# A change to a kernel

A Trainium2 kernel in Tile. Each change is traced through the code before it is run; then its result is given, and at the end why.

## The inputs

From the reference program:

~~~python
D_MODEL = 2048
BATCH = 1
SEQ = 512
DEPTH = 2
MEM_TOKENS = 256
EPS = 1e-6
ROPE_THETA = 10000.0
Q_BLOCK = 128
MLA_HEADS = D_MODEL // 256
QK_NOPE_DIM = 128
QK_ROPE_DIM = 64
QK_HEAD_DIM = QK_NOPE_DIM + QK_ROPE_DIM
V_HEAD_DIM = 128
Q_LORA_RANK = D_MODEL // 4
KV_LORA_RANK = D_MODEL // 8
MLA_WIDTH = MLA_HEADS * V_HEAD_DIM
CONV_WIDTH = D_MODEL // 4
CONV_K = 3
MEM_HEADS = 4
MEM_HEAD_DIM = D_MODEL // 16
MEM_WIDTH = MEM_HEADS * MEM_HEAD_DIM
MIX_WIDTH = MLA_WIDTH + CONV_WIDTH + MEM_WIDTH
IN_SPLITS = (Q_LORA_RANK, KV_LORA_RANK, QK_ROPE_DIM, CONV_WIDTH, CONV_WIDTH, CONV_WIDTH, MEM_WIDTH, MIX_WIDTH)
IN_COLS = Q_LORA_RANK + KV_LORA_RANK + QK_ROPE_DIM + 3 * CONV_WIDTH + MEM_WIDTH + MIX_WIDTH
kernel_name = "hybrid_mla_shortconv_memory_encoder"
_drawn_inputs = setup_inputs
def setup_inputs(seed: int = 0) -> dict:
    key = jax.random.key(seed)
    ks = jax.random.split(key, 16)
    f32 = jnp.float32
    def w(k, shape, fan_in):
        return jax.random.normal(k, shape, f32) * (fan_in ** -0.5)
    def gain(k, shape):
        return 1.0 + 0.02 * jax.random.normal(k, shape, f32)
    x = jax.random.normal(ks[0], (BATCH, SEQ, D_MODEL), f32)
    mem = jax.random.normal(ks[1], (BATCH, MEM_TOKENS, D_MODEL), f32)
    offset = jax.random.randint(ks[2], (BATCH, 1), 0, 4096, dtype=jnp.int32)
    positions = (offset + jnp.arange(SEQ, dtype=jnp.int32)[None, :]).astype(jnp.int32)
    return {
        "x": x,
        "mem": mem,
        "positions": positions,
        "pre_norm_g": gain(ks[3], (DEPTH, D_MODEL)),
        "w_in": w(ks[4], (DEPTH, D_MODEL, IN_COLS), D_MODEL),
        "q_norm_g": gain(ks[5], (DEPTH, Q_LORA_RANK)),
        "w_uq": w(ks[6], (DEPTH, Q_LORA_RANK, MLA_HEADS * QK_HEAD_DIM), Q_LORA_RANK),
        "kv_norm_g": gain(ks[7], (DEPTH, KV_LORA_RANK)),
        "w_ukv": w(ks[8], (DEPTH, KV_LORA_RANK, MLA_HEADS * (QK_NOPE_DIM + V_HEAD_DIM)), KV_LORA_RANK),
        "conv_w": w(ks[9], (DEPTH, CONV_K, CONV_WIDTH), CONV_K),
        "mem_norm_g": gain(ks[10], (DEPTH, D_MODEL)),
        "w_mk": w(ks[11], (DEPTH, D_MODEL, MEM_WIDTH), D_MODEL),
        "w_mv": w(ks[12], (DEPTH, D_MODEL, MEM_WIDTH), D_MODEL),
        "w_o": w(ks[13], (DEPTH, MIX_WIDTH, D_MODEL), MIX_WIDTH),
        "post_norm_g": gain(ks[14], (DEPTH, D_MODEL)),
    }
def setup_inputs(seed=0):
    import zlib
    import numpy as np
    out = dict(_drawn_inputs(seed))
    spreads = {}
    factors = {'q_norm_g': 8.0, 'kv_norm_g': 8.0, 'mem_norm_g': 8.0}
    for name, (base, spread) in spreads.items():
        noise = np.random.default_rng([zlib.crc32(name.encode()), seed]).standard_normal(out[name].shape)
        drawn = base * np.exp(spread * noise) if base else spread * noise
        out[name] = __import__('jax').numpy.asarray(drawn.astype(out[name].dtype))
    for name, factor in factors.items():
        out[name] = (out[name] * factor).astype(out[name].dtype)
    return out
~~~

## The kernel

This version passes the check below.

~~~python
import concourse.bass as bass
import concourse.tile as tile
from concourse import mybir
from concourse.masks import make_identity
F32 = mybir.dt.float32
F32R = mybir.dt.float32r
I32 = mybir.dt.int32
AF = mybir.ActivationFunctionType
ALU = mybir.AluOpType
AX = mybir.AxisListType
P = 128
D = 2048
S = 512
KT = D // P
NT = S // P
MT = 256
HEADS = 8
NOPE = 128
ROPE = 64
HALF = ROPE // 2
QR_ = 512
KVR = 256
EPS = 1e-6
O_Q, O_KV, O_PE = 0, 512, 768
O_GB, O_GC, O_XI, O_QM, O_G = 832, 1344, 1856, 2368, 2880
SC_MLA = 192 ** -0.5
SC_MEM = 128 ** -0.5
INV_FREQ = [
    1.0, 0.749894202, 0.562341332, 0.421696514, 0.316227764, 0.237137362, 0.177827939, 0.133352146,
    0.100000001, 0.0749894157, 0.0562341288, 0.0421696492, 0.0316227786, 0.0237137359, 0.0177827943,
    0.0133352149, 0.00999999978, 0.00749894232, 0.00562341325, 0.00421696482, 0.00316227786,
    0.00237137382, 0.00177827943, 0.00133352145, 0.00100000005, 0.000749894185, 0.000562341302,
    0.000421696488, 0.000316227786, 0.000237137385, 0.00017782794, 0.00013335215,
]
def inv_two_pi_parts(n, bits=12):
    from fractions import Fraction
    pi = Fraction(3141592653589793238462643383279502884197169399375105820974944592307816406286209, 10 ** 78)
    rest = 1 / (2 * pi)
    parts = []
    for _ in range(n):
        e = 0
        while rest * Fraction(2) ** e < 2 ** (bits - 1):
            e += 1
        m = int(rest * Fraction(2) ** e)
        part = Fraction(m) / Fraction(2) ** e
        parts.append(float(part))
        rest -= part
    return parts
MAGIC = 1.5 * 2.0 ** 23
TWO_PI = 6.283185307179586
PI_DOWN = 3.1415925
class Program:
    def __init__(self, nc, tc):
        self.nc = nc
        self.tc = tc
        self.steps = []
    def add(self, fn, descs=()):
        self.steps.append((list(descs), fn))
    def run(self, wraw, whi, wlo):
        nc = self.nc
        seq = [d for descs, _ in self.steps for d in descs]
        raws, outs = {}, {}
        state = {"dma": 0, "split": 0}
        def dma(upto):
            while state["dma"] < min(upto, len(seq)):
                c = state["dma"]
                t = wraw.tile([P, 1024], F32, tag="wr", name=f"wr{c}")
                off = 0
                for src in seq[c].srcs:
                    n = 1
                    for d in src.shape[1:]:
                        n *= d
                    dst = t[:, off:off + n]
                    if len(src.shape) == 3:
                        dst = dst.rearrange("p (a b) -> p a b", b=src.shape[2])
                    nc.sync.dma_start(dst, src)
                    off += n
                raws[c] = (t, off)
                state["dma"] += 1
        def split(upto):
            while state["split"] < min(upto, len(seq)):
                c = state["split"]
                dma(c + 1)
                t, n = raws.pop(c)
                if seq[c].alloc is None:
                    hi = whi.tile([P, 1024], F32R, tag="wh", name=f"wh{c}")
                    lo = wlo.tile([P, 1024], F32R, tag="wl", name=f"wl{c}")
                else:
                    hi, lo = seq[c].alloc(c)
                nc.scalar.copy(hi[:, :n], t[:, :n])
                nc.vector.tensor_tensor(lo[:, :n], t[:, :n], hi[:, :n].bitcast(F32), op=ALU.subtract)
                outs[c] = (hi, lo)
                state["split"] += 1
        c = 0
        for descs, fn in self.steps:
            args = []
            for k in range(len(descs)):
                split(c + 1)
                ahead = 1
                while c + ahead < len(seq) and (seq[c + ahead].early or ahead == 1):
                    ahead += 1
                dma(c + 2 + ahead - 1)
                split(c + ahead)
                args.append(outs.pop(c))
                c += 1
            fn(*args)
class Chunk:
    def __init__(self, *srcs, alloc=None, early=False):
        self.srcs = srcs
        self.alloc = alloc
        self.early = early
def encoder(tc, x, mem, positions, pre_norm_g, w_in, q_norm_g, w_uq, kv_norm_g, w_ukv, conv_w,
            mem_norm_g, w_mk, w_mv, w_o, post_norm_g, inv_freq, out):
    from contextlib import ExitStack
    nc = tc.nc
    depth = w_in.shape[0]
    pr = Program(nc, tc)
    es = ExitStack()
    def pool(name, bufs=1, **kw):
        return tc.tile_pool(name=name, bufs=bufs, reuse_waits="tile", **kw)
    const = es.enter_context(pool("const"))
    stat = es.enter_context(pool("stat", bufs=4))
    wraw = es.enter_context(pool("wraw", bufs=3))
    whi = es.enter_context(pool("whi", bufs=2))
    wlo = es.enter_context(pool("wlo", bufs=2))
    hpool = es.enter_context(pool("h"))
    big = es.enter_context(pool("big", bufs=4))
    mkv = es.enter_context(pool("mkv"))
    psA = es.enter_context(tc.tile_pool(name="psA", bufs=4, space=bass.MemoryType.PSUM))
    psS = es.enter_context(tc.tile_pool(name="psS", bufs=2, space=bass.MemoryType.PSUM))
    psM = es.enter_context(tc.tile_pool(name="psM", bufs=2, space=bass.MemoryType.PSUM))
    dram = es.enter_context(tc.tile_pool(name="dram", bufs=1, space=bass.MemoryType.DRAM))
    G = {}
    n_id, flip = [0], [0]
    def nm(s):
        n_id[0] += 1
        return f"{s}_{n_id[0]}"
    def add(*items):
        for o in items:
            if isinstance(o, tuple):
                pr.add(o[1], o[0])
            else:
                pr.add(o)
    def acc(w=512, dt=F32):
        return psA.tile([P, w], dt, tag="acc", name=nm("acc"))
    def psc(w=512, dt=F32):
        return psS.tile([P, w], dt, tag="sc", name=nm("sc"))
    def pms(w=512, dt=F32):
        return psM.tile([P, w], dt, tag="ms", name=nm("ms"))
    def ptr(dt=F32):
        flip[0] ^= 1
        return (pms if flip[0] else psc)(dt=dt)
    def small(w=1, tag="st"):
        return stat.tile([P, w], F32, tag=tag, name=nm("st"))
    def mm3(ps, a, b, first, last):
        (ah, al), (bh, bl) = a, b
        nc.tensor.matmul(ps, ah, bh, start=first, stop=False)
        nc.tensor.matmul(ps, ah, bl, start=False, stop=False)
        nc.tensor.matmul(ps, al, bh, start=False, stop=last)
    def split_to(hi, lo, src):
        nc.scalar.copy(hi, src)
        nc.vector.tensor_tensor(lo, src, hi.bitcast(F32), op=ALU.subtract)
    def rsqrt_mean(ssq, n, w=1):
        ms = small(w, "ms")
        nc.gpsimd.tensor_scalar(ms, ssq, 1.0 / n, EPS, op0=ALU.mult, op1=ALU.add)
        r = small(w, "r")
        nc.gpsimd.tensor_tensor(r, ms, G["mhalf"][:, :w], op=ALU.pow)
        return r
    def row(t, src):
        nc.scalar.dma_start(t, src.partition_broadcast(P))
    def setup():
        ident = const.tile([P, P], F32, name="ident")
        make_identity(nc, ident)
        identr = const.tile([P, P], F32R, name="identr")
        nc.vector.tensor_copy(identr, ident)
        mhalf = const.tile([P, 4], F32, name="mhalf")
        nc.gpsimd.memset(mhalf, -0.5)
        ones = const.tile([P, P], F32, name="ones")
        nc.gpsimd.memset(ones, 1.0)
        G.update(ident=ident, identr=identr, mhalf=mhalf, ones=ones)
    def tables():
        pool_ = G["ap"]
        n = NT * HALF
        scr = pool_.tile([P, 6, n], F32, tag="KH", name="ropescr")
        pi = const.tile([P, NT], I32, name="posi")
        with nc.allow_non_contiguous_dma("positions"):
            nc.scalar.dma_start(pi, positions.rearrange("o (t p) -> p (o t)", p=P))
        pf = const.tile([P, NT], F32, name="posf")
        nc.vector.tensor_copy(pf, pi)
        inv = const.tile([P, HALF], F32, name="inv")
        row(inv, inv_freq)
        ang, a2, q, f, tot, c = (scr[:, i, :] for i in range(6))
        for t in range(NT):
            nc.vector.tensor_scalar_mul(ang[:, t * HALF:(t + 1) * HALF], inv, pf[:, t:t + 1])
        a1 = pool_.tile([P, n], F32R, tag="KL", name="ra1")
        nc.vector.tensor_copy(a1, ang)
        nc.vector.tensor_tensor(a2, ang, a1.bitcast(F32), op=ALU.subtract)
        ti = pool_.tile([P, n], I32, tag="VH", name="rti")
        parts = inv_two_pi_parts(5)
        nc.vector.memset(tot, 0.0)
        terms = [(a, k) for k in range(4, -1, -1) for a in (a2, a1.bitcast(F32))]
        for a, k in terms:
            nc.vector.tensor_scalar_mul(ti, a, parts[k])
            nc.vector.scalar_tensor_tensor(f, a, parts[k], ti, op0=ALU.mult, op1=ALU.subtract)
            nc.vector.tensor_tensor(tot, tot, f, op=ALU.add)
        cos2 = const.tile([P, NT, 2, HALF], F32, name="cos2")
        sin2 = const.tile([P, NT, 2, HALF], F32, name="sin2")
        for shift, dst in ((0.0, None), (0.25, cos2)):
            src = tot
            if shift:
                nc.vector.tensor_scalar_add(q, tot, shift)
                src = q
            nc.vector.tensor_scalar(f, src, MAGIC, None, op0=ALU.add)
            nc.vector.tensor_scalar(f, f, MAGIC, None, op0=ALU.subtract)
            nc.vector.tensor_tensor(f, src, f, op=ALU.subtract)
            nc.vector.tensor_scalar_mul(f, f, TWO_PI)
            nc.vector.tensor_scalar(f, f, PI_DOWN, -PI_DOWN, op0=ALU.min, op1=ALU.max)
            nc.scalar.activation(c, f, AF.Sin)
            c3 = c.rearrange("p (t i) -> p t i", i=HALF)
            if dst is None:
                nc.vector.tensor_scalar_mul(sin2[:, :, 0, :], c3, -1.0)
                nc.vector.tensor_copy(sin2[:, :, 1, :], c3)
            else:
                nc.vector.tensor_copy(dst[:, :, 0, :], c3)
                nc.vector.tensor_copy(dst[:, :, 1, :], c3)
        G.update(cos2=cos2, sin2=sin2)
    def open_pool(key, name):
        def f():
            cm = pool(name)
            G[key + "_cm"] = cm
            G[key] = cm.__enter__()
        return f
    def close_pool(key):
        def f():
            G.pop(key + "_cm").__exit__(None, None, None)
            G.pop(key)
        return f
    def mem_begin():
        bp = G["bp"]
        G["mH"] = bp.tile([P, KT, MT], F32R, tag="mH", name=nm("mH"))
        G["mL"] = bp.tile([P, KT, MT], F32R, tag="mL", name=nm("mL"))
    def mem_chunk(l, c):
        def f():
            bp = G["bp"]
            cs = slice(c * 512, (c + 1) * 512)
            raw = bp.tile([P, 2, 512], F32, tag="x" if c % 2 else "hs", name=nm("mraw"), bufs=2)
            nc.scalar.dma_start(raw, mem[0].rearrange("(t p) c -> p t c", p=P)[:, :, cs])
            g = bp.tile([P, 512], F32, tag="mg", name=nm("mg"), bufs=2)
            row(g, mem_norm_g[l, cs])
            mg = bp.tile([P, 2, 512], F32, tag="g1" if c % 2 else "mn", name=nm("mn"))
            for t in range(2):
                nc.vector.tensor_tensor(mg[:, t, :], raw[:, t, :], g, op=ALU.mult)
            G[f"mraw{c}"] = (raw, mg)
        def b():
            raw = G[f"mraw{c}"][1]
            for q in range(2):
                ps = ptr()
                for j in range(2):
                    for t in range(2):
                        nc.tensor.transpose(ps[:, (2 * j + t) * P:(2 * j + t + 1) * P],
                                            raw[:, t, (2 * q + j) * P:(2 * q + j + 1) * P], G["ident"])
                kt = 4 * c + 2 * q
                split_to(G["mH"][:, kt:kt + 2, :], G["mL"][:, kt:kt + 2, :], ps.rearrange("p (j c) -> p j c", j=2))
        return f, b
    def mem_scale():
        mssq = const.tile([P, 2, 4], F32, name="mssq")
        for c in range(4):
            for t in range(2):
                nc.scalar.activation(psc(), G[f"mraw{c}"][0][:, t, :], AF.Square, accum_out=mssq[:, t, c:c + 1])
        ssq = const.tile([P, 2], F32, name="mssq2")
        nc.vector.tensor_reduce(ssq, mssq, axis=AX.X, op=ALU.add)
        ms = const.tile([P, 2], F32, name="mms")
        nc.gpsimd.tensor_scalar(ms, ssq, 1.0 / D, EPS, op0=ALU.mult, op1=ALU.add)
        rm = const.tile([P, 2], F32, name="rm")
        nc.gpsimd.tensor_tensor(rm, ms, G["mhalf"][:, :2], op=ALU.pow)
        rb = G["bp"].tile([P, 2, P], F32, tag="hs", name="rb", bufs=2)
        for t in range(2):
            nc.vector.tensor_scalar_mul(rb[:, t, :], G["ones"], rm[:, t:t + 1])
        G["rm"], G["rb"] = rm, rb
    def mem_scale_row():
        rrow = const.tile([P, MT], F32, name="rrow")
        ps = psc()
        for t in range(2):
            nc.tensor.matmul(ps[:, t * P:(t + 1) * P], G["rb"][:, t, :], G["ident"], start=True, stop=True)
        nc.scalar.copy(rrow, ps[:, :MT])
        G["rrow"] = rrow
    def pair_desc(w, col, kg, n=256):
        return Chunk(w[kg * 512:(kg + 1) * 512, col:col + n].rearrange("(a p) c -> p a c", p=P))
    def row_desc(w, col, kp, n=512, **kw):
        return Chunk(w[kp * 256:(kp + 1) * 256, col:col + n].rearrange("(a p) c -> p a c", p=P), **kw)
    def mem_proj(l):
        def kstep(pair, kg):
            def f(ch):
                hi, lo = (a.rearrange("p (j c) -> p j c", j=4) for a in ch)
                if kg == 0:
                    G[f"ma{pair}"] = [acc(), acc()]
                a = G[f"ma{pair}"]
                for i in range(2):
                    for j in range(4):
                        kt = 4 * kg + j
                        mm3(a[i][:, :MT],
                            (hi[:, j, i * P:(i + 1) * P], lo[:, j, i * P:(i + 1) * P]),
                            (G["mH"][:, kt, :], G["mL"][:, kt, :]), kt == 0, kt == KT - 1)
                if kg == 3:
                    if pair == 0:
                        G["mkf"] = mkv.tile([P, 4, MT], F32, tag="mkf", name=nm("mkf"))
                    for i in range(2):
                        nc.vector.tensor_tensor(G["mkf"][:, 2 * pair + i, :], a[i][:, :MT], G["rrow"], op=ALU.mult)
            return f
        def vstep(kp):
            def f(ch):
                hi, lo = (a.rearrange("p (j c) -> p j c", j=2) for a in ch)
                if kp == 0:
                    G["ma0"] = [acc(), acc()]
                a = G["ma0"]
                for t in range(2):
                    for j in range(2):
                        kt = 2 * kp + j
                        sl = slice(t * P, (t + 1) * P)
                        mm3(a[t], (G["mH"][:, kt, sl], G["mL"][:, kt, sl]),
                            (hi[:, j, :], lo[:, j, :]), kt == 0, kt == KT - 1)
                if kp == 7:
                    G["mvf"] = mkv.tile([P, 2, 512], F32, tag="mvf", name=nm("mvf"))
                    for t in range(2):
                        nc.scalar.activation(G["mvf"][:, t, :], a[t], AF.Copy, scale=G["rm"][:, t:t + 1])
            return f
        steps = []
        for kg in range(4):
            for pair in range(2):
                steps.append(([pair_desc(w_mk[l], pair * 256, kg)], kstep(pair, kg)))
        for kp in range(8):
            steps.append(([row_desc(w_mv[l], 0, kp)], vstep(kp)))
        return steps
    def alloc_h():
        G["h"] = [(hpool.tile([P, 4, S], F32R, tag=f"hH{g}", name=nm("hH")),
                   hpool.tile([P, 4, S], F32R, tag=f"hL{g}", name=nm("hL"))) for g in range(4)]
    def norm_tile(t, xt, l):
        bp = G["bp"]
        n = bp.tile([P, D], F32, tag="hs", name=nm("hs"), bufs=2)
        ssq = small()
        nc.scalar.activation(n, xt, AF.Square, accum_out=ssq)
        r = rsqrt_mean(ssq, D)
        nc.vector.scalar_tensor_tensor(n, xt, r, G["g1row"], op0=ALU.mult, op1=ALU.mult)
        return n
    def transpose_half(t, n, half):
        for q in (2 * half, 2 * half + 1):
            ps = ptr()
            for j in range(4):
                kt = 4 * q + j
                nc.tensor.transpose(ps[:, j * P:(j + 1) * P], n[:, kt * P:(kt + 1) * P], G["ident"])
            p3 = ps.rearrange("p (j c) -> p j c", j=4)
            split_to(G["h"][q][0][:, :, t * P:(t + 1) * P], G["h"][q][1][:, :, t * P:(t + 1) * P], p3)
    def load_g1(l):
        def f():
            G["g1row"] = G["bp"].tile([P, D], F32, tag="g1", name=nm("g1row"))
            row(G["g1row"], pre_norm_g[l])
        return f
    def first_norm(t):
        def f():
            xt = G["bp"].tile([P, D], F32, tag="x", name=nm("x"), bufs=2)
            nc.scalar.dma_start(xt, x[0, t * P:(t + 1) * P, :])
            G[f"hs{t}"] = norm_tile(t, xt, 0)
        return f
    def trans(t):
        return [lambda: transpose_half(t, G[f"hs{t}"], 0), lambda: transpose_half(t, G.pop(f"hs{t}"), 1)]
    def hs_kt(kt, sl=slice(None)):
        hH, hL = G["h"][kt // 4]
        return hH[:, kt % 4, sl], hL[:, kt % 4, sl]
    def latents(l):
        def lat_step(kp, w):
            def f(ch):
                hi, lo = (a[:, :2 * w].rearrange("p (j c) -> p j c", j=2) for a in ch)
                if kp == 0:
                    G["la"] = [acc() for _ in range(NT)]
                for t in range(NT):
                    for j in range(2):
                        kt = 2 * kp + j
                        mm3(G["la"][t][:, :w], hs_kt(kt, slice(t * P, (t + 1) * P)),
                            (hi[:, j, :], lo[:, j, :]), kt == 0, kt == KT - 1)
            return f
        def normalise(views, n, grow):
            ssq = small(NT, "ssq4")
            jt = G["ap"].tile([P, n], F32, tag="P", name=nm("junk"), bufs=2)
            for t, v in enumerate(views):
                nc.scalar.activation(jt, v, AF.Square, accum_out=ssq[:, t:t + 1])
            r = rsqrt_mean(ssq, n, NT)
            for t, v in enumerate(views):
                nc.vector.scalar_tensor_tensor(v, v, r[:, t:t + 1], grow, op0=ALU.mult, op1=ALU.mult)
        def transpose_latent(views, n, tag):
            ap = G["ap"]
            k = n // P
            cH = ap.tile([P, k, S], F32R, tag=tag + "H", name=nm("cH"))
            cL = ap.tile([P, k, S], F32R, tag=tag + "L", name=nm("cL"))
            for j in range(k):
                ps = ptr()
                for t in range(NT):
                    nc.tensor.transpose(ps[:, t * P:(t + 1) * P], views[t][:, j * P:(j + 1) * P], G["ident"])
                split_to(cH[:, j, :], cL[:, j, :], ps)
            G[tag] = (cH, cL)
        def kv_a():
            ap = G["ap"]
            grow = ap.tile([P, KVR], F32, tag="PTL", name=nm("kvg"))
            row(grow, kv_norm_g[l])
            raw = ap.tile([P, NT, KVR], F32, tag="KH", name=nm("kvraw"))
            kp = ap.tile([P, NT, 2, HALF], F32, tag="VH", name=nm("kpraw"))
            for t in range(NT):
                nc.scalar.copy(raw[:, t, :], G["la"][t][:, :KVR])
                nc.scalar.copy(kp[:, t], G["la"][t][:, KVR:KVR + ROPE].rearrange("p (s i) -> p s i", s=2))
            st["kv"] = [raw[:, t, :] for t in range(NT)]
            normalise(st["kv"], KVR, grow)
            scr = ap.tile([P, 2, NT, 2, HALF], F32, tag="PTH", name=nm("kps"))
            m1, m2 = scr[:, 0], scr[:, 1]
            nc.vector.tensor_tensor(m1, kp, G["cos2"], op=ALU.mult)
            nc.vector.tensor_tensor(m2[:, :, 0, :], kp[:, :, 1, :], G["sin2"][:, :, 0, :], op=ALU.mult)
            nc.vector.tensor_tensor(m2[:, :, 1, :], kp[:, :, 0, :], G["sin2"][:, :, 1, :], op=ALU.mult)
            nc.vector.tensor_tensor(m1, m1, m2, op=ALU.add)
            krA = ap.tile([P, NT, 2, ROPE], F32R, tag="qs", name=nm("krA"), bufs=2)
            krB = ap.tile([P, NT, 2, ROPE], F32R, tag="qs", name=nm("krB"), bufs=2)
            kr = m1.rearrange("p t s i -> p t (s i)")
            for d in range(2):
                nc.scalar.copy(krA[:, :, d, :], kr)
                nc.vector.tensor_tensor(krB[:, :, d, :], kr, krA[:, :, d, :].bitcast(F32), op=ALU.subtract)
            st["kr"] = (krA, krB)
        def kv_b():
            transpose_latent(st["kv"], KVR, "ckv")
            for key, src in zip(("KA", "KB"), st["kr"]):
                ps = ptr(dt=F32R)
                for t in range(NT):
                    nc.tensor.transpose(ps[:, t * P:(t + 1) * P],
                                        src[:, t].rearrange("p d i -> p (d i)"), G["identr"])
                G[key] = G["ap"].tile([P, S], F32R, tag=key, name=nm(key))
                nc.scalar.copy(G[key], ps.bitcast(F32))
        def q_a():
            ap = G["ap"]
            grow = ap.tile([P, QR_], F32, tag="VL", name=nm("qg"))
            row(grow, q_norm_g[l])
            raw = [ap.tile([P, NT // 2, QR_], F32, tag=tg, name=nm("qraw")) for tg in ("QH", "QL")]
            st["q"] = [raw[t // 2][:, t % 2, :] for t in range(NT)]
            for t in range(NT):
                nc.scalar.copy(st["q"][t], G["la"][t])
            normalise(st["q"], QR_, grow)
        def q_b():
            transpose_latent(st["q"], QR_, "cq")
        st = {}
        kv = [([row_desc(w_in[l], O_KV, kp, KVR + ROPE)], lat_step(kp, KVR + ROPE)) for kp in range(8)]
        q = [([row_desc(w_in[l], O_Q, kp)], lat_step(kp, QR_)) for kp in range(8)]
        add(*q, q_a, *kv[:4], q_b, *kv[4:], kv_a)
        return kv_b
    def q_rope_steps(l, grp):
        wl = w_uq[l].rearrange("(a p) (h c) -> p a h c", p=P, c=NOPE + ROPE)
        desc = Chunk(*[wl[:, a, grp * 4:grp * 4 + 4, NOPE:] for a in range(4)])
        st = {}
        def products(ch):
            hi, lo = (a.rearrange("p (j c) -> p j c", j=4) for a in ch)
            cH, cL = G["cq"]
            G["QR"] = G["ap"].tile([P, 4, S], F32R, tag="QR", name=nm("QR"))
            banks = [psc(), psc()]
            ps = [banks[t // 2][:, (t % 2) * 256:(t % 2 + 1) * 256] for t in range(NT)]
            for t in range(NT):
                sl = slice(t * P, (t + 1) * P)
                for j in range(4):
                    mm3(ps[t], (cH[:, j, sl], cL[:, j, sl]), (hi[:, j, :], lo[:, j, :]), j == 0, j == 3)
            for t in range(NT):
                q4 = ps[t].rearrange("p (h s i) -> p h s i", h=4, s=2)
                scr = G["ap"].tile([P, 2, 4, 2, HALF], F32, tag="P", name=nm("rscr"), bufs=2)
                m1, m2 = scr[:, 0], scr[:, 1]
                cos, sin = G["cos2"][:, t], G["sin2"][:, t]
                for s in range(2):
                    nc.vector.tensor_tensor(m1[:, :, s, :], q4[:, :, s, :],
                                            cos[:, s:s + 1, :].broadcast_to([P, 4, HALF]), op=ALU.mult)
                    nc.vector.tensor_tensor(m2[:, :, s, :], q4[:, :, 1 - s, :],
                                            sin[:, s:s + 1, :].broadcast_to([P, 4, HALF]), op=ALU.mult)
                nc.vector.tensor_tensor(m1, m1, m2, op=ALU.add)
                st[t] = scr
        def turn(t):
            def g():
                ap = G["ap"]
                qs = ap.tile([P, 4, 2, ROPE], F32R, tag="qs", name=nm("qs"), bufs=2)
                mr = st.pop(t)[:, 0].rearrange("p h s i -> p h (s i)")
                split_to(qs[:, :, 0, :], qs[:, :, 1, :], mr)
                pt = pms(dt=F32R)
                for h in range(4):
                    nc.tensor.transpose(pt[:, h * P:(h + 1) * P],
                                        qs[:, h].rearrange("p s i -> p (s i)"), G["identr"])
                nc.scalar.copy(G["QR"][:, :, t * P:(t + 1) * P], pt.bitcast(F32).rearrange("p (h c) -> p h c", h=4))
            return g
        return [([desc], products)] + [turn(t) for t in range(NT)]
    def qkv_steps(l, pair):
        wl = w_uq[l].rearrange("(a p) (h c) -> p a h c", p=P, c=NOPE + ROPE)
        qdesc = Chunk(*[wl[:, :, 2 * pair + i, :NOPE] for i in range(2)])
        kdesc = Chunk(w_ukv[l].rearrange("(a p) c -> p a c", p=P)[:, :, pair * 512:(pair + 1) * 512])
        def fq(i):
            def g(*ch):
                ap = G["ap"]
                if ch:
                    G["qw"] = ch[0]
                    G["Q"] = tuple(ap.tile([P, 2, S], F32R, tag=tg, name=nm(tg)) for tg in ("QH", "QL"))
                hi, lo = (a[:, i * 512:(i + 1) * 512].rearrange("p (j c) -> p j c", j=4) for a in G["qw"])
                cH, cL = G["cq"]
                ps = psc()
                for j in range(4):
                    mm3(ps, (hi[:, j, :], lo[:, j, :]), (cH[:, j, :], cL[:, j, :]), j == 0, j == 3)
                split_to(G["Q"][0][:, i, :], G["Q"][1][:, i, :], ps)
            return g
        def fk(i):
            def g(*ch):
                ap = G["ap"]
                if ch:
                    G["kw"] = tuple(a.rearrange("p (j c) -> p j c", j=2) for a in ch[0])
                    G["K"] = tuple(ap.tile([P, 2, S], F32R, tag=tg, name=nm(tg)) for tg in ("KH", "KL"))
                hi, lo = G["kw"]
                cH, cL = G["ckv"]
                ps = psc()
                for j in range(2):
                    mm3(ps, (hi[:, j, i * 256:i * 256 + P], lo[:, j, i * 256:i * 256 + P]),
                        (cH[:, j, :], cL[:, j, :]), j == 0, j == 1)
                split_to(G["K"][0][:, i, :], G["K"][1][:, i, :], ps)
            return g
        def fv(b):
            def g():
                ap = G["ap"]
                if b == 0:
                    G["V"] = tuple(ap.tile([P, NT, 256], F32R, tag=tg, name=nm(tg)) for tg in ("VH", "VL"))
                hi, lo = (a.rearrange("p j (h c) -> p j h c", h=2)[:, :, :, NOPE:] for a in G["kw"])
                cH, cL = G["ckv"]
                ps = pms()
                for i in range(2):
                    sl = slice((2 * b + i) * P, (2 * b + i + 1) * P)
                    for j in range(2):
                        mm3(ps[:, i * 256:(i + 1) * 256].rearrange("p (h c) -> p h c", h=2),
                            (cH[:, j, sl], cL[:, j, sl]), (hi[:, j], lo[:, j]), j == 0, j == 1)
                p3 = ps.rearrange("p (i c) -> p i c", i=2)
                split_to(G["V"][0][:, 2 * b:2 * b + 2, :], G["V"][1][:, 2 * b:2 * b + 2, :], p3)
            return g
        return [([qdesc], fq(0)), ([], fq(1)), ([kdesc], fk(0)), ([], fk(1)), ([], fv(0)), ([], fv(1))]
    def mem_kv_steps(l, pair):
        def f():
            ap = G["ap"]
            G["K"] = tuple(ap.tile([P, 2, MT], F32R, tag=tg, name=nm(tg)) for tg in ("KH", "KL"))
            G["V"] = tuple(ap.tile([P, 2, 256], F32R, tag=tg, name=nm(tg)) for tg in ("VH", "VL"))
            split_to(G["K"][0], G["K"][1], G["mkf"][:, 2 * pair:2 * pair + 2, :])
            split_to(G["V"][0], G["V"][1], G["mvf"][:, :, pair * 256:(pair + 1) * 256])
            G["Q"] = G["Qm"][pair]
        return [f]
    def head_steps(j, i, rope_i, keys, scale):
        kts = keys // P
        st = {}
        def score(t):
            def g():
                ap = G["ap"]
                QH, QL = G["Q"]
                KH, KL = G["K"]
                sl = slice(t * P, (t + 1) * P)
                ps = psc()[:, :keys]
                mm3(ps, (QH[:, i, sl], QL[:, i, sl]), (KH[:, i, :], KL[:, i, :]), True, rope_i is None)
                if rope_i is not None:
                    q = G["QR"][:, rope_i, sl]
                    nc.tensor.matmul(ps, q, G["KA"], start=False, stop=False)
                    nc.tensor.matmul(ps, q, G["KB"], start=False, stop=True)
                nmax = small(1, "nm")
                nc.vector.tensor_reduce(nmax, ps, axis=AX.X, op=ALU.max, negate=True)
                nb = small(1, "nb")
                nc.vector.tensor_scalar_mul(nb, nmax, scale)
                pt = ap.tile([P, keys], F32, tag="P", name=nm("P"), bufs=2)
                tot = small(1, "tot")
                nc.scalar.activation(pt, ps, AF.Exp, bias=nb, scale=scale, accum_out=tot)
                rec = small(1, "rec")
                nc.vector.reciprocal(rec, tot)
                nc.vector.tensor_scalar_mul(pt, pt, rec)
                st[t] = pt
            return g
        def trans(t):
            def g():
                ap = G["ap"]
                if t % 2 == 0:
                    st["PT"] = tuple(ap.tile([P, kts, 256], F32R, tag=tg, name=nm(tg)) for tg in ("PTH", "PTL"))
                pt = st.pop(t)
                ps = pms()[:, :keys]
                for k in range(kts):
                    nc.tensor.transpose(ps[:, k * P:(k + 1) * P], pt[:, k * P:(k + 1) * P], G["ident"])
                sl = slice((t % 2) * P, (t % 2 + 1) * P)
                split_to(st["PT"][0][:, :, sl], st["PT"][1][:, :, sl], ps.rearrange("p (k c) -> p k c", k=kts))
            return g
        def av(b):
            def g():
                if b == 0:
                    st["o"] = acc()
                VH, VL = G["V"]
                PH, PL = st["PT"]
                ds = slice(i * P, (i + 1) * P)
                for k in range(kts):
                    mm3(st["o"][:, b * 256:(b + 1) * 256], (VH[:, k, ds], VL[:, k, ds]),
                        (PH[:, k, :], PL[:, k, :]), k == 0, k == kts - 1)
                if b == 1:
                    y = G["y"][j]
                    nc.vector.tensor_tensor(y, st["o"], y, op=ALU.mult)
            return g
        return {"S": [score(t) for t in range(NT)], "T": [trans(t) for t in range(NT)], "A": [av(b) for b in range(2)]}
    def feature_pair(l, col, evac):
        out_ = []
        st = {}
        def step(kg):
            def f(ch):
                hi, lo = (a.rearrange("p (j c) -> p j c", j=4) for a in ch)
                if kg == 0:
                    st["a"] = [acc(), acc()]
                for i in range(2):
                    for j in range(4):
                        kt = 4 * kg + j
                        mm3(st["a"][i], (hi[:, j, i * P:(i + 1) * P], lo[:, j, i * P:(i + 1) * P]),
                            hs_kt(kt), kt == 0, kt == KT - 1)
                if kg == 3:
                    for i in range(2):
                        evac(i, st["a"][i])
            return f
        for kg in range(4):
            out_.append(([pair_desc(w_in[l], col, kg)], step(kg)))
        return out_
    def gate_pair(l, p):
        def evac(i, ps):
            j = 2 * p + i
            if 8 <= j < 12:
                s = G["ap"].tile([P, S], F32, tag="P", name=nm("sg"), bufs=2)
                nc.scalar.activation(s, ps, AF.Silu)
                nc.vector.tensor_tensor(G["y"][j], G["y"][j], s, op=ALU.mult)
            else:
                nc.scalar.activation(G["y"][j], ps, AF.Silu)
        return feature_pair(l, O_G + p * 256, evac)
    def qmem_pair(l, p):
        def evac(i, ps):
            if i == 0:
                G.setdefault("Qm", {})[p] = tuple(
                    G["ap"].tile([P, 2, S], F32R, tag=tg, name=nm(tg)) for tg in ("QH", "QL"))
            split_to(G["Qm"][p][0][:, i, :], G["Qm"][p][1][:, i, :], ps)
        return feature_pair(l, O_QM + p * 256, evac)
    def conv_pairs(l, p):
        st = {}
        def ev_gc(i, ps):
            nc.scalar.copy(G["y"][8 + 2 * p + i], ps)
        def ev_xi(i, ps):
            if i == 0:
                st["u"] = G["ap"].tile([P, 2, S + 2], F32, tag="u", name=nm("u"))
                nc.gpsimd.memset(st["u"][:, :, 0:1], 0.0)
                nc.gpsimd.memset(st["u"][:, :, S + 1:S + 2], 0.0)
            c = 2 * p + i
            y, u, w = G["y"][8 + c], st["u"], G["cw"]
            nc.vector.tensor_tensor(u[:, i, 1:S + 1], ps, y, op=ALU.mult)
            nc.vector.tensor_scalar_mul(y, u[:, i, 0:S], w[:, 0, c:c + 1])
            for k in (1, 2):
                nc.vector.scalar_tensor_tensor(y, u[:, i, k:k + S], w[:, k, c:c + 1], y, op0=ALU.mult, op1=ALU.add)
        def ev_gb(i, ps):
            y = G["y"][8 + 2 * p + i]
            nc.vector.tensor_tensor(y, ps, y, op=ALU.mult)
        return (feature_pair(l, O_GC + p * 256, ev_gc) + feature_pair(l, O_XI + p * 256, ev_xi)
                + feature_pair(l, O_GB + p * 256, ev_gb))
    def start_mix(l):
        def f():
            G["big"] = [big.tile([P, 4, S], F32, tag="big", name=nm("y")) for _ in range(4)]
            G["y"] = [G["big"][j // 4][:, j % 4, :] for j in range(16)]
            cw = const.tile([P, 3, 4], F32, tag=f"cw{l}", name=f"cw{l}")
            with nc.allow_non_contiguous_dma("conv taps"):
                for k in range(3):
                    nc.scalar.dma_start(cw[:, k, :], conv_w[l, k].rearrange("(c p) -> p c", p=P))
            G["cw"] = cw
        return f
    def mixer(l, kv_b):
        feats = []
        for p in range(4):
            feats += gate_pair(l, p)
        feats += conv_pairs(l, 0) + conv_pairs(l, 1)
        feats += gate_pair(l, 4)[:4]
        feats += qmem_pair(l, 0) + gate_pair(l, 6) + qmem_pair(l, 1) + gate_pair(l, 7) + gate_pair(l, 5)
        slots = [[] for _ in range(len(feats))]
        slots[1] += [kv_b]
        def project(pair, s0):
            qkv = qkv_steps(l, pair)
            r = q_rope_steps(l, pair // 2) if pair % 2 == 0 else []
            slots[s0] += r[:1]
            slots[s0 + 1] += qkv[:2] + r[1:3]
            slots[s0 + 2] += r[3:]
            slots[s0 + 3] += qkv[2:]
        def heads(a, b, s0):
            for h, k in ((a, s0), (b, s0 + 4)):
                slots[k] += h["S"][0:2]
                slots[k + 1] += h["T"][0:2]
                slots[k + 2] += h["A"][0:1] + h["S"][2:4]
                slots[k + 3] += h["T"][2:4]
                slots[k + 4] += h["A"][1:2]
        project(0, 0)
        base = 5
        for pair in range(4):
            hd = [head_steps(2 * pair + i, i, (2 * pair + i) % 4, S, SC_MLA) for i in range(2)]
            heads(*hd, base)
            if pair < 3:
                project(pair + 1, base + 7)
            base += 11
        for pair, base in ((0, 48), (1, 56)):
            slots[base - 1] += mem_kv_steps(l, pair)
            for i, k in ((0, base), (1, base + 3)):
                h = head_steps(12 + 2 * pair + i, i, None, MT, SC_MEM)
                slots[k] += h["S"][0:2]
                slots[k + 1] += h["T"][0:2] + h["S"][2:4]
                slots[k + 2] += h["A"][0:1]
                slots[k + 3] += h["T"][2:4]
                slots[k + 4] += h["A"][1:2]
        for f, sl in zip(feats, slots):
            add(f, *sl)
    KORDER = [4, 5, 0, 1, 2, 3, 6, 7]
    def split_y():
        G["yT"] = {}
        tiles = [(hpool.tile([P, 4, S], F32R, tag=f"hH{g}", name=nm("yH")),
                  hpool.tile([P, 4, S], F32R, tag=f"hL{g}", name=nm("yL"))) for g in range(4)]
        for n, kp in enumerate(KORDER):
            for i in range(2):
                kt = 2 * kp + i
                H, L = tiles[n // 2]
                s = (n % 2) * 2 + i
                split_to(H[:, s, :], L[:, s, :], G["y"][kt])
                G["yT"][kt] = (H[:, s, :], L[:, s, :])
    def out_proj(l):
        st = {}
        last = l == depth - 1
        hold = 8 if last else 3
        def products(ch, kp, t, first, final):
            hi, lo = (a.rearrange("p (j c) -> p j c", j=2) for a in ch)
            sl = slice(t * P, (t + 1) * P)
            for j in range(2):
                yH, yL = G["yT"][2 * kp + j]
                mm3(st["a"][t], (yH[:, sl], yL[:, sl]), (hi[:, j, :], lo[:, j, :]),
                    first and j == 0, final and j == 1)
        def evac(cg, t):
            cs = slice(cg * 512, (cg + 1) * 512)
            nc.scalar.activation(psc(), st["a"][t], AF.Square, accum_out=st["ssq"][t][:, cg:cg + 1])
            nc.vector.tensor_tensor(st["og"][t][:, cs], st["a"][t], st[f"g{cg}"], op=ALU.mult)
        def gain(cg):
            st[f"g{cg}"] = G["bp"].tile([P, 512], F32, tag="g2", name=nm("g2"), bufs=2)
            row(st[f"g{cg}"], post_norm_g[l, cg * 512:(cg + 1) * 512])
        def step(cg, n):
            def f(ch):
                if cg == 0 and n == 0:
                    gain(0)
                if cg < 3 and n == 1:
                    gain(cg + 1)
                if n == 0:
                    st["a"] = [acc() for _ in range(NT)]
                    if cg == 0:
                        st["og"] = [big.tile([P, D], F32, tag="big", name=nm("og")) for _ in range(NT)]
                        st["ssq"] = [small(4, f"ssqo{t}") for t in range(NT)]
                for t in range(NT):
                    products(ch, KORDER[n], t, n == 0, n == 7)
                if n == 7:
                    for t in range(NT):
                        evac(cg, t)
            return f
        def final(*chs):
            if hold == 8:
                st["a"] = [acc() for _ in range(NT)]
            for t in range(NT):
                for n, ch in zip(range(8 - hold, 8), chs):
                    products(ch, KORDER[n], t, n == 0, n == 7)
                evac(3, t)
                residual(l, st, t)
        def held(n):
            if last:
                if n < 6:
                    return lambda c: tuple(
                        G["bp"].tile([P, 1024], F32R, tag=f"fin{k}{n}", name=f"fin{k}{n}") for k in "hl")
                return None
            if n == 7:
                return lambda c: tuple(mkv.tile([P, 1024], F32R, tag=tg, name=nm("wx")) for tg in ("mkf", "mvf"))
            return None
        steps = []
        for cg in range(4):
            for n in range(8 if cg < 3 else 8 - hold):
                steps.append(([row_desc(w_o[l], cg * 512, KORDER[n])], step(cg, n)))
        steps.append(([row_desc(w_o[l], 3 * 512, KORDER[n], alloc=held(n), early=last) for n in range(8 - hold, 8)],
                      final))
        return steps
    def residual_begin(l):
        def f():
            if l == depth - 1:
                G["src"], G["dst"] = G["dst"], out[0]
            else:
                load_g1(l + 1)()
                G["src"], G["dst"] = x[0], dram.tile([S, D], F32, name=nm("xs"))
        return f
    def residual(l, st, t):
        last = l == depth - 1
        rows = slice(t * P, (t + 1) * P)
        xt = G["bp"].tile([P, D], F32, tag="x", name=nm("xr"), bufs=2)
        nc.scalar.dma_start(xt, G["src"][rows, :])
        tot = small(1, "tot2")
        nc.vector.tensor_reduce(tot, st["ssq"][t], axis=AX.X, op=ALU.add)
        r = rsqrt_mean(tot, D)
        w = 512 if last else D
        for c in range(0, D, w):
            cs = slice(c, c + w)
            nc.vector.scalar_tensor_tensor(xt[:, cs], st["og"][t][:, cs], r, xt[:, cs], op0=ALU.mult, op1=ALU.add)
            nc.sync.dma_start(G["dst"][rows, cs], xt[:, cs])
        if not last:
            G[f"hs{t}"] = norm_tile(t, xt, l + 1)
    add(setup, open_pool("bp", "bp0"), mem_begin)
    ms = mem_proj(0)
    mc = [mem_chunk(0, c) for c in range(4)]
    nt, tr = [first_norm(t) for t in range(NT)], [trans(t) for t in range(NT)]
    t_ = [h for t in tr for h in t]
    add(mc[0][0], mc[1][0], mc[0][1], ms[0], mc[1][1], mc[2][0], ms[1], mc[2][1], mc[3][0], ms[2], ms[3],
        mc[3][1], ms[4], mem_scale, load_g1(0), alloc_h, nt[0], ms[5], mem_scale_row, ms[6], nt[1], ms[7],
        t_[0], ms[8], t_[1], nt[2], ms[9], t_[2], ms[10], t_[3], nt[3], ms[11], t_[4], ms[12], t_[5], ms[13],
        t_[6], ms[14], t_[7], ms[15], close_pool("bp"))
    for l in range(depth):
        add(open_pool("ap", f"ap{l}"))
        if l == 0:
            add(tables)
        add(start_mix(l))
        mixer(l, latents(l))
        add(close_pool("ap"), open_pool("bp", f"bp{l + 1}"), split_y)
        os_ = out_proj(l)
        if l + 1 < depth:
            add(mem_begin)
            mc = [mem_chunk(l + 1, c) for c in range(4)]
            for k, o in enumerate(os_[:-1]):
                if k % 5 == 2 and k // 5 < 4:
                    add(mc[k // 5][0])
                if k % 5 == 4 and k // 5 < 4:
                    add(mc[k // 5][1])
                if k == 22:
                    add(residual_begin(l))
                add(o)
            ms = mem_proj(l + 1)
            add(os_[-1], alloc_h, *ms[:3], t_[0], ms[3], t_[1], *ms[4:6], t_[2], ms[6], t_[3], *ms[7:10],
                t_[4], ms[10], t_[5], *ms[11:13], t_[6], ms[13], t_[7], *ms[14:])
        else:
            add(*os_[:-8], residual_begin(l), *os_[-8:])
        add(close_pool("bp"))
    with tc.manual_schedule(engines={mybir.EngineType.PE}):
        pr.run(wraw, whi, wlo)
    es.close()
_INS = ["x", "mem", "positions", "pre_norm_g", "w_in", "q_norm_g", "w_uq", "kv_norm_g", "w_ukv", "conv_w",
        "mem_norm_g", "w_mk", "w_mv", "w_o", "post_norm_g"]
def kernel(**inputs):
    import numpy as np
    import concourse.bacc as bacc
    from concourse.bass_utils import run_bass_kernel_spmd
    nc = bacc.Bacc("TRN2", target_bir_lowering=False, num_devices=1, dynamic_dma_scratch_size=1024)
    arrays, args = {}, []
    named = [(n, np.ascontiguousarray(inputs[n])) for n in _INS]
    named.append(("inv_freq", np.array(INV_FREQ, np.float32)))
    for name, a in named:
        arrays[f"in_{name}_dram"] = a
        args.append(nc.dram_tensor(f"in_{name}_dram", a.shape, mybir.dt.from_np(a.dtype), kind="ExternalInput").ap())
    args.append(nc.dram_tensor("out_0_dram", (1, S, D), F32, kind="ExternalOutput").ap())
    with tile.TileContext(nc) as tc:
        encoder(tc, *args)
    r = run_bass_kernel_spmd(nc, [arrays], core_ids=[0])
    return r.results[0]["out_0_dram"]
~~~

## The check

Each version is built for the chip and then run in the instruction-level simulator with its race detector on. The run must end, and the outputs must be finite and agree with the reference within bounds. A version can fail by a data race, a semaphore race, a deadlock, NaN or inf, wrong values, a read of memory that it has not written, or a refusal by the build. The simulator fills memory that was never written with NaN and refuses most reads of bytes that still belong to an earlier tile. Tile gives a tile its slot at its first write; tiles of one tag take their slots in the order in which the code first writes them, while other ready work may be reordered; a deadlock over slots is found when the kernel is built.

## Change 1, to the kernel above

~~~diff
--- before.py
+++ after.py
@@ -422,7 +422,6 @@
                 nc.vector.tensor_tensor(krB[:, :, d, :], kr, krA[:, :, d, :].bitcast(F32), op=ALU.subtract)
             st["kr"] = (krA, krB)
         def kv_b():
-            transpose_latent(st["kv"], KVR, "ckv")
             for key, src in zip(("KA", "KB"), st["kr"]):
                 ps = ptr(dt=F32R)
                 for t in range(NT):
@@ -445,7 +444,7 @@
         kv = [([row_desc(w_in[l], O_KV, kp, KVR + ROPE)], lat_step(kp, KVR + ROPE)) for kp in range(8)]
         q = [([row_desc(w_in[l], O_Q, kp)], lat_step(kp, QR_)) for kp in range(8)]
         add(*q, q_a, *kv[:4], q_b, *kv[4:], kv_a)
-        return kv_b
+        return (lambda: transpose_latent(st["kv"], KVR, "ckv")), kv_b
     def q_rope_steps(l, grp):
         wl = w_uq[l].rearrange("(a p) (h c) -> p a h c", p=P, c=NOPE + ROPE)
         desc = Chunk(*[wl[:, a, grp * 4:grp * 4 + 4, NOPE:] for a in range(4)])
@@ -671,14 +670,15 @@
         feats += gate_pair(l, 4)[:4]
         feats += qmem_pair(l, 0) + gate_pair(l, 6) + qmem_pair(l, 1) + gate_pair(l, 7) + gate_pair(l, 5)
         slots = [[] for _ in range(len(feats))]
-        slots[1] += [kv_b]
-        def project(pair, s0):
+        slots[2] += [kv_b[0]]
+        slots[3] += [kv_b[1]]
+        def project(pair, s0, late=0):
             qkv = qkv_steps(l, pair)
             r = q_rope_steps(l, pair // 2) if pair % 2 == 0 else []
             slots[s0] += r[:1]
             slots[s0 + 1] += qkv[:2] + r[1:3]
             slots[s0 + 2] += r[3:]
-            slots[s0 + 3] += qkv[2:]
+            slots[s0 + 3 + late] += qkv[2:]
         def heads(a, b, s0):
             for h, k in ((a, s0), (b, s0 + 4)):
                 slots[k] += h["S"][0:2]
@@ -686,8 +686,8 @@
                 slots[k + 2] += h["A"][0:1] + h["S"][2:4]
                 slots[k + 3] += h["T"][2:4]
                 slots[k + 4] += h["A"][1:2]
-        project(0, 0)
-        base = 5
+        project(0, 0, 1)
+        base = 6
         for pair in range(4):
             hd = [head_steps(2 * pair + i, i, (2 * pair + i) % 4, S, SC_MLA) for i in range(2)]
             heads(*hd, base)
~~~

### Trace

1. Hunks in order.
 - `kv_b` loses `transpose_latent(st["kv"], KVR, "ckv")`. What stays is the KA/KB loop: `ptr` banks, the `krA`/`krB` tiles of tag "qs", and tags "KA" and "KB".
 - `latents` returns a pair: a lambda for the ckv transposes (raw of tag "KH", tags "ckvH"/"ckvL", `ptr` banks), and the shortened `kv_b`.
 - `mixer`: `slots[1] += [kv_b]` becomes `slots[2] += [kv_b[0]]` and `slots[3] += [kv_b[1]]`. `project` gains `late`, which shifts only `qkv[2:]` (tags KH, KL, VH, VL).
 - `project(0, 0, 1)` and `base = 6`: all MLA heads and later projections move one slot down.

2. Are the indices in range, and do the names resolve? `feats` has 16 (gates 0-3) + 24 (conv) + 4 + 4 + 4 + 4 + 4 + 4 = 64 steps. Bases are now 6, 17, 28, 39. The last pair reaches 39 + 8 = 47, so every index is below 64. `mixer(l, latents(l))` passes the pair as `kv_b`, and `kv_b[0]` and `kv_b[1]` are both callables without arguments, as `fn(*args)` with empty descs needs. The lambda reads `st` when it is called, after `kv_a` has set `st["kv"]`. This closes.

3. Does slot 47 now collide with the memory heads? The second head of pair 3 puts A[1] in slot 47, and `slots[base - 1] += mem_kv_steps(l, pair)` with base 48 is also slot 47. The heads loop runs first, so the list is [av(1), mem_kv]. `av` reads `G["V"]` and `st["PT"]` before they are rebound. `feats[47]` is the last step of `qmem_pair(l, 0)`, whose evac first-writes new QH/QL tiles ahead of the slot's list. The old Q is last read by S[2:4] at slot 39 + 4 + 2 = 45, earlier on the PE. Nothing waits backwards here.

4. Middle trip: project(1, 13). Slot 14 has A[1] of pair 0's second head (10 + 4), then fq(0) and fq(1) write a new Q, whose predecessor was last read by S[2:4] at slot 12. Slot 16 writes new K and V, after A[1] at 14. Slot 17 starts the next heads. For project(2, 24), the new QR is written from slot 24 on, and pair 1's last scores are at 17 + 4 + 2 = 23. All the relative distances are kept. The gate for head 0 comes from feats[3] and is used at slot 10.

5. First trip, slots 0 to 6, written out as the changed code lists them:
 - slot 0: `products` for rope group 0
 - slot 1: fq(0), fq(1), turn(0), turn(1)
 - slot 2: ckv transposes, turn(2), turn(3)
 - slot 3: KA/KB loop
 - slot 4: fk(0), fk(1), fv(0), fv(1)
 - slot 5: empty of head work
 - slot 6: first scores.

6. Who writes ckv, KA and KB before their readers? ckv is written in slot 2 and first read by fk(0) in slot 4. KA and KB are written in slot 3 and read in slot 6. The raw latent under tag "KH" is read in slot 2 and its successor K is first written in slot 4. No reader precedes its writer in code order.

7. What shares storage with the moved KA/KB loop? Its sources are `st["kr"] = (krA, krB)`, allocated in `kv_a` by `ap.tile([P, NT, 2, ROPE], F32R, tag="qs", name=nm("krA"), bufs=2)` and the same for krB. With bufs=2 these two tiles fill tag "qs" of pool "ap". `turn(t)` allocates `qs = ap.tile([P, 4, 2, ROPE], F32R, tag="qs", name=nm("qs"), bufs=2)` from the same pool and tag. Could turn(0) find a free slot? Before the change, slot 1 listed `kv_b` ahead of `qkv[:2] + r[1:3]`, so the transposes reading krA and krB preceded turn(0). Now turn(0) sits in slot 1 and turn(2) in slot 2, while those transposes sit in slot 3.

8. Follow turn(0). The first write to its tile is `split_to(qs[:, :, 0, :], qs[:, :, 1, :], mr)`, an ACT copy. It needs a "qs" slot, so either krA or krB has to be released. krA is read by the krB subtraction and by the slot 3 transposes `nc.tensor.transpose(ps[:, t * P:(t + 1) * P], src[:, t].rearrange(...), G["identr"])`; krB is read by the second trip of that loop. Neither tile is released until the PE has executed slot 3.

9. Can the PE reach slot 3 without turn(0)? The whole program is traced under `with tc.manual_schedule(engines={mybir.EngineType.PE})`, so PE instructions keep the code's order. turn(0) issues four transposes of `qs[:, h]` into `pt`, which need the split's data, and these stand ahead of the slot 3 transposes on the PE. The Trainium skill's PSUM page adds that TensorE matmuls start and complete in program order and only weight loads are pulled ahead, so the chip offers no way round either. The chain is: turn(0)'s ACT copy waits for krA or krB to be released; that release waits for slot 3's PE transposes; those wait behind turn(0)'s PE transposes; and those wait for turn(0)'s ACT copy. The cycle is closed.

10. Might reordering on ACT or DVE break it? Reordering does not create a third "qs" buffer, and the only missing readers of krA and krB are PE instructions at a fixed place. The tag's first-write order is krA, krB, then turn(0), with krA and krB written in `kv_a` long before. The scratch tiles add a second pressure: `products` needs four "P" tiles with bufs=2, so scr 2 waits for turn(0)'s split to read scr 0. That stalls further and frees nothing.

11. Remaining places, briefly. `ptr` parity is unchanged in count: two calls for ckv and two for KA/KB. Operands and dtypes of the moved instructions are unaltered, so no new operand needs a legality check. No tile grows, so no space sum arises.

12. Weighing. The index shifts, the slot 47 meeting, and the K, V, Q and QR lifetimes hold. The "qs" tag does not: two buffers are held by krA and krB across turn(0), whose PE work precedes their last readers in fixed PE order. This holds in layer 0 on every schedule, before any value could be computed. The expected outcome is a deadlock over slots, found when the kernel is built.

Verdict before the run: it deadlocks (chance of passing: 3 in 100).

### Result

The version deadlocked.

~~~text
DeadlockException: Deadlock detected!
Tile u_407_3833 (needed by I-3834, InstMemset from kernel.py::642) is waiting for a slot of tag 'u' of pool 'ap0' (bufs=1); all of that tag's slots are held by u_294_2948.
Tile qs_133_1630 (needed by I-1631, InstTensorCopy from kernel.py::161) is waiting for a slot of tag 'qs' of pool 'ap0' (bufs=2); all of that tag's slots are held by krA_118_1442, krB_119_1443.
Tile rscr_127_1550 (needed by I-1551, InstTensorTensor from kernel.py::468) is waiting for a slot of tag 'P' of pool 'ap0' (bufs=2); all of that tag's slots are held by rscr_125_1538, rscr_126_1544.
Tile wh38_1714 (needed by I-1716, InstTensorCopy from kernel.py::90) is waiting for a slot of tag 'wh' of pool 'whi' (bufs=2); all of that tag's slots are held by wh36_1594, wh37_1650.
Tile wr41_1790 (needed by I-1791, InstDMACopy from kernel.py::76) is waiting for a slot of tag 'wr' of pool 'wraw' (bufs=3); all of that tag's slots are held by wr38_1648, wr39_1712, wr40_1758.
If the tiles on a line above must be live at the same time, raise bufs= for their tag or give some of them another tag.
  line 853, in kernel: with tile.TileContext(nc) as tc:
~~~

## Trying a fix

Steps 7 to 9 found it: qs_133_1630, wanted by I-1631, is turn(0)'s tile, and krA_118_1442 with krB_119_1443 holds both "qs" buffers until slot 3. Tags "KL" and "VL" are idle from kv_a until slot 4, so they can carry krA and krB.

~~~diff
--- before.py
+++ after.py
@@ -415,6 +415,6 @@
             nc.vector.tensor_tensor(m2[:, :, 1, :], kp[:, :, 0, :], G["sin2"][:, :, 1, :], op=ALU.mult)
             nc.vector.tensor_tensor(m1, m1, m2, op=ALU.add)
-            krA = ap.tile([P, NT, 2, ROPE], F32R, tag="qs", name=nm("krA"), bufs=2)
-            krB = ap.tile([P, NT, 2, ROPE], F32R, tag="qs", name=nm("krB"), bufs=2)
+            krA = ap.tile([P, NT, 2, ROPE], F32R, tag="KL", name=nm("krA"))
+            krB = ap.tile([P, NT, 2, ROPE], F32R, tag="VL", name=nm("krB"))
             kr = m1.rearrange("p t s i -> p t (s i)")
             for d in range(2):
~~~

turn(0) and turn(1) find both "qs" buffers free, and their splits release the "P" scratches. Each moved tile needs 2 KiB per partition inside a 4 KiB tag, so no space is added. ra1 and the qg row are last read before kv_a; K and V first write in slot 4, after the slot 3 transposes. The remaining risk is a later slot cycle that this one hid; the recounted PSUM, "P" and "u" orders show none. Chance of passing: 91 in 100.

The patched version passed the check.

The run confirms the cause and the choice of tags in the simulator; the patched version was not run on a chip. The patch cures the fault for the check and gives up no part of the change. It ties `krA` and `krB` to the slots of K and V, whose next tiles already follow the slot 3 transposes in PE order. Raising "qs" to `bufs=4` is another place to mend, at 4 KiB more per partition, which no run tested.

## Why change 1 failed

The deciding rule comes from the code: `manual_schedule` keeps PE instructions in code order, so a tile whose last reader is a PE instruction cannot be released for PE work that stands ahead of that reader. Before the change, `slots[1] += [kv_b]` ran before `project` appended the turns, so the last readers of `krA` and `krB` preceded `turn(0)`.

On a chip. The build stops while the instructions are being ordered, so no program exists and nothing reaches a chip.

The trace in hindsight. The forecast was right, and by the real cause; steps 7, 8 and 9 decide it. One detail is off: step 4 says the new QR is written from slot 24 on, but `products` in slot 24 only calls `ap.tile` for it. Its first write is the copy in `turn(0)`, slot 25, which is later still, so the conclusion holds.

The message confirms step 10's second pressure on tag "P". That stall hangs on the same cycle, and the patched version lets it drain without touching "P". The slot 47 meeting and the shifted K, V, Q and QR lifetimes, closed in steps 3 and 4, also stand in the patched version.

To carry over. When a change delays last readers on the fixed-order PE, and the tiles they read fill a tag, list the later tiles of that tag in the order of their first writes and check that no PE consumer of a tile that needs one of those slots now stands ahead of those readers.
